# A change to a kernel

A Trainium2 kernel in raw Bass. Each change is traced through the code before it is run; then its result is given, and at the end why.

## The inputs

From the reference program:

~~~python
D_MODEL = 1024
BATCH = 1
SEQ = 512
DEPTH = 1
CHUNK = 64
N_META = 16
PAD = CHUNK - N_META
A_KDIM = 128
A_HEADS = D_MODEL // A_KDIM
A_FDIM = A_HEADS * A_KDIM
A_WIDTH = D_MODEL // 2
A_VDIM = A_WIDTH // A_HEADS
POOL_WINDOWS = (2, 4, 8, 16)
B_GROUPS = 4
B_WIDTH = D_MODEL // 2
B_GDIM = B_WIDTH // B_GROUPS
N_BRANCH = 2
SPLITS = (A_FDIM, 2 * A_FDIM, 2 * A_FDIM + A_WIDTH, 2 * A_FDIM + 2 * A_WIDTH,
          2 * A_FDIM + 2 * A_WIDTH + B_WIDTH, 2 * A_FDIM + 2 * A_WIDTH + B_WIDTH + D_MODEL)
IN_COLS = 2 * A_FDIM + 2 * A_WIDTH + B_WIDTH + N_BRANCH * D_MODEL
D_FF = ((8 * D_MODEL // 3 + 127) // 128) * 128
CONV_W = 3
EPS = 1e-6
DEPTH_2 = 2
HEAD_DIM = 64
N_Q_HEADS = 12
N_KV_HEADS_A = 4
N_MEM_HEADS = 4
N_MEM = 256
MIX_WIDTH = (N_Q_HEADS + N_MEM_HEADS) * HEAD_DIM
W_IN_A = (N_Q_HEADS + 2 * N_KV_HEADS_A + N_MEM_HEADS) * HEAD_DIM
W_IN_B = (3 * N_Q_HEADS + N_MEM_HEADS) * HEAD_DIM
WINDOW = 128
BLOCK = 128
GRID_W = 64
NA_ROWS_MAX = 8
NA_COLS = 16
def setup_inputs(seed=0):
    out = dict(first_inputs(seed))
    for name, value in second_inputs(seed + 1).items():
        if name != "x":
            out[name + "_2"] = value
    return out
def setup_inputs(seed=0):
    import zlib
    import numpy as np
    out = dict(_drawn_inputs(seed))
    spreads = {}
    factors = {'b_f': 8.0,
     'head_norm_g': 2.733,
     'conv_b': 8.0,
     'norm_mix_2': 6.479,
     'norm_ffn_2': 2.726,
     'norm_mem_2': 8.0,
     'norm_final_2': 2.875,
     'sink_a_2': 4.831}
    for name, (base, spread) in spreads.items():
        noise = np.random.default_rng([zlib.crc32(name.encode()), seed]).standard_normal(out[name].shape)
        drawn = base * np.exp(spread * noise) if base else spread * noise
        out[name] = __import__('jax').numpy.asarray(drawn.astype(out[name].dtype))
    for name, factor in factors.items():
        out[name] = (out[name] * factor).astype(out[name].dtype)
    return out
~~~

## The kernel

This version passes the check below. Parts that the changes do not touch are left out, as marked.

~~~python
from contextlib import ExitStack
import concourse.bass as bass
from concourse import mybir
from concourse.alu_op_type import AluOpType as ALU
ACT = mybir.ActivationFunctionType
AX = mybir.AxisListType
F32 = mybir.dt.float32
F32R = mybir.dt.float32r
U8 = mybir.dt.uint8
P = 128
D = 1024
KD = D // P
SEQ = 512
META = 16
T1 = META + SEQ
HALF = T1 // 2
EPS = 1e-6
# ... lines 18 to 21 left out
CHUNKS = SEQ // P
# ... lines 23 to 32 left out
GRID_R, GRID_C = 8, 64
# ... lines 34 to 36 left out
UNIT = KD * P
def columns():
    at, n = {}, 0
    for name, width in (("lb0", 8), ("lb1", 8), ("norm1", 8), ("b_f", 8), ("head_g", 4), ("pool_scale", 4),
                        ("norm2", 8), ("conv_w", 3 * FT), ("conv_b", FT), ("final_g", 8), ("mix_g", 16),
                        ("ffn_g", 16), ("mem_g", 8), ("out_g", 8), ("sink", QH)):
        at[name] = n
# ... lines 44 to 47 left out
    at, n = {}, 0
    for name, width in (("ident", P), ("ones", P), ("pair_ones", P), ("restart", T1), ("first_counts", 64),
                        ("eps", 1), ("slopes", QH)):
        at[name] = n
# ... lines 52 to 55 left out
def build(nc, t):
    pc, cc = columns(), constant_columns()
    ctx = ExitStack()
    with ctx:
        def sem(name):
            return ctx.enter_context(nc.semaphore(name))
        fixed = [(nc.sbuf_usable_end - nc.sbuf_bytes_remaining + 31) // 32 * 32]
        def sb(at, name, shape, dt=F32):
            size = 1 if dt == U8 else 4
            for n in shape[1:]:
                size *= n
            x = nc.alloc_sbuf_tensor_at(name, shape, dt, offset=at[0])
            at[0] += (size + 31) // 32 * 32
            return x
        par = sb(fixed, "par", [P, pc["all"]])
# ... lines 71 to 76 stand in the diff
        H = sb(fixed, "H", [P, KD, T1])
        z_hi = sb(fixed, "z_hi", [P, KD, T1], F32R)
        z_lo = sb(fixed, "z_lo", [P, KD, T1], F32R)
        region = fixed[0]
        at = [region]
        x_rows = sb(at, "x_rows", [P, CHUNKS, D])
        meta_rows = sb(at, "meta_rows", [META, D])
        mask_rows = sb(at, "mask_rows", [P, LEVELS * P])
        at = [region]
# ... lines 86 to 92 left out
        at = [scratch]
        sq = [sb(at, f"sq{i}", [P, T1]) for i in range(2)]
        acc = sb(at, "acc", [P, T1])
        rstd = sb(at, "rstd", [P, T1])
        sig = sb(at, "sig", [P, T1])
# ... lines 98 to 100 left out
        at = [scratch + 5 * 4 * T1]
# ... lines 102 to 104 left out
        at = [region]
        mix_hi = sb(at, "mix_hi", [P, KD, T1], F32R)
        mix_lo = sb(at, "mix_lo", [P, KD, T1], F32R)
        at = [region]
# ... lines 109 to 120 left out
        at = [scratch + 5 * 4 * T1]
# ... lines 122 to 130 left out
        at = [region]
# ... lines 132 to 137 left out
        at = [fixed[0] - 2 * 4 * KD * T1]
        ls = [sb(at, f"ls{i}", [P, 4, 3 * P]) for i in range(3)]
        bias = [sb(at, f"bias{i}", [P, GRID_R * (48 + 32 + 32)]) for i in range(3)]
# ... lines 141 to 143 left out
        at = [region]
        out_rows = sb(at, "out_rows", [P, CHUNKS, D])
        at = [scratch]
# ... lines 147 to 160 left out
        ps = [ctx.enter_context(nc.psum_tensor(f"ps{i}", [P, 2, 512], F32)) for i in range(4)]
        def out528(i):
            return ps[i][:, :, 0:HALF]
        def two(x):
            return x.rearrange("p (b n) -> p b n", b=2)
        ident = con[:, cc["ident"]:cc["ident"] + P]
        ones = con[:, cc["ones"]:cc["ones"] + P]
        pair_ones = con[:, cc["pair_ones"]:cc["pair_ones"] + P]
        restart = con[:, cc["restart"]:cc["restart"] + T1]
        eps = con[:, cc["eps"]:cc["eps"] + 1]
        def vec(name, i=0):
            return par[:, bass.ds(pc[name] + i, 1)]
# ... lines 173 to 184 left out
        ps_free = [sem(f"ps_free{i}") for i in range(2)]
# ... lines 186 to 198 left out
        class Round:
# ... lines 200 to 203 left out
            def at(self, name, count):
                return self.sems[name], count + self.base[name]
        def rounds(prefix, *counts, start={}):
            sems = stage(prefix, *counts[0])
            base, out = {n: start.get(n, 0) for n in sems}, []
            for c in counts:
                out.append(Round(sems, dict(base)))
# ... lines 211 to 217 stand in the diff
            "norm", norm_counts, norm_counts, plain, *[norm_counts] * 4, plain)
        norm_a, norm_f = (norm_a0, norm_a1), (norm_f0, norm_f1)
        ffn_counts = {"conv": 6 * FH, "sig": 2 * FH, "si": 2 * FH, "hi": 2 * FH, "lo": 2 * FH}
# ... lines 221 to 230 left out
        att_loaded, out_turned, out_copied, out_sent = (sem("att_loaded"), sem("out_turned"), sem("out_copied"),
# ... lines 232 to 234 left out
        for half in "ab":
# ... lines 236 to 242 left out
        UNITS, WIDTHS = {}, []
        for name, count, width in STREAM:
            UNITS[name] = len(WIDTHS)
            WIDTHS += [width] * count
        FREED, so_far = {}, (0, 0)
        for name, a, b in ([("qf", 8, 8), ("v", 1, 0), ("ogpin", 4, 0), ("pool", 2, 2), ("gates", 8, 8), ("oa", 2, 2),
# ... lines 249 to 255 left out
            so_far = (so_far[0] + a, so_far[1] + b)
        POOLED = tuple(1 + x for x in FREED["gates"])
        def psv(tokens, i):
            return ps[i][:, :, 0:HALF] if tokens == T1 else ps[i][:, 0, 0:tokens]
        def shaped(tokens, x):
            return two(x[:, 0:T1]) if tokens == T1 else x[:, 0:tokens]
# ... lines 262 to 275 left out
        def head_steps(eng, step):
            for h in range(3):
                step(h, h, h, 0)
            with eng.Fori(0, QH // 3 - 1) as g:
                for r in range(3):
# ... lines 281 to 286 stand in the diff
            if this == after:
                with eng.Fori(0, count) as i:
                    body(i, this)
            else:
                with eng.Fori(0, count - 1) as i:
# ... lines 292 to 394 left out
        def _(pool):
# ... lines 396 to 401 left out
            def norm_odd(s, tokens, order=None):
                for k in range(1, KD, 2):
                    pool.wait_ge(*s.at("hi", k + 1))
                    lo, z, hi = z_lo[:, k, 0:tokens], sq[k % 2][:, 0:tokens], z_hi[:, k, 0:tokens].bitcast(F32)
                    if order:
                        lo, z, hi = blocked(lo), natural(z), blocked(hi)
# ... lines 408 to 477 left out
            for l in range(2):
# ... lines 479 to 482 left out
                pool.wait_ge(ps_free[1], FREED[f"v{l}"][1] + 1)
# ... lines 484 to 486 left out
                def prepare(h, g, r):
# ... lines 488 to 490 left out
                    if l == 1:
# ... lines 492 to 503 left out
                        x.then_inc(s["bias"], 1)
# ... lines 505 to 510 left out
        def _(act):
            def split_hi(n, s, width=UNIT):
                act.wait_ge(w_loaded[s], (n - s) * 8 + 16)
                act.wait_ge(used, n + 1)
                act.activation(w_hi[s][:, 0:width], raw[s][:, 0:width], ACT.Copy).then_inc(hi_done, 1)
# ... lines 516 to 518 left out
            for k in range(KD):
                act.wait_ge(x_turned, k + 1)
                act.activation(H[:, k, META:], ps[k % 2][:, 0, :], ACT.Copy).then_inc(x_copied, 1)
            act.wait_ge(meta_turned, 1)
            act.activation(H[:, :, 0:META], ps[2][:, 0, 0:KD * META].rearrange("p (k t) -> p k t", k=KD), ACT.Copy)\
               .then_inc(x_copied, 1)
            split_hi(0, 0)
            split_hi(1, 1)
            def squares(s, tokens, x):
                for k in range(KD):
# ... lines 529 to 542 stand in the diff
                    if order:
                        hi, z = blocked(hi), natural(z)
                    act.wait_ge(*s.at("z", k + 1))
# ... lines 546 to 552 stand in the diff
                split_hi(n + 2 * h + 2, 0)
                act.wait_ge(used, n + 2 * h + 3)
                act.activation(two(sig[:, :]), out528(0), ACT.Sigmoid).then_inc(qs["sig"], 1)
                split_hi(n + 2 * h + 3, 1)
# ... lines 557 to 566 left out
            act.activation(V[:, 0:2, :], ps[0][:, :, :], ACT.Copy).then_inc(ps_free[0], 1)
            act.activation(V0[:, :], ps[2][0:META, 0, :], ACT.Copy).then_inc(vs["act"], 1)
            split_hi(n + 5, 1)
            n = UNITS["ogpin"]
            def og_step(j):
                split_hi(n + 2 * j + 2, 0)
                act.wait_ge(used, n + 2 * j + 3)
                act.activation(two(sig[:, :]), out528(0), ACT.Sigmoid).then_inc(ops["sig"], 1)
                split_hi(n + 2 * j + 3, 1)
                act.wait_ge(used, n + 2 * j + 4)
                act.activation(two(pin[:, j, PADC:]), out528(1), ACT.Copy).then_inc(ops["pin"], 1)
            with act.Fori(0, 4) as j:
                og_step(j)
            for g in range(4):
                act.wait_ge(pools["sum"], g + 1)
# ... lines 582 to 585 left out
            def head(h):
                act.wait_ge(mx["scan"], h + 1)
                act.activation(lf[:, :], qf[:, 2 * h + 1, :], ACT.Ln, scale=lbc[:, 1, bass.ds(h, 1)],
                               bias=lbc[:, 0, bass.ds(h, 1)]).then_inc(mx["ln"], 1)
# ... lines 590 to 596 left out
                act.activation(qe[:, :], A[:, META:], ACT.Exp).then_inc(mx["qe_exp"], 1)
                act.activation(dec[:, 0:3], A[:, META + P - 1:META + 3 * P:P], ACT.Exp).then_inc(mx["qe_exp"], 1)
# ... lines 599 to 614 left out
            def pair(p):
# ... lines 616 to 618 left out
                act.activation(qf[:, 4 * p, META:], ps[3][:, 0, :], ACT.Copy).then_inc(mx["o_read"], 1)
                act.activation(qf[:, 4 * p, 0:META], ps[3][:, 1, 96:96 + META], ACT.Copy).then_inc(mx["o_read"], 1)
# ... lines 621 to 624 left out
            for g in range(4):
                act.activation(z_hi[:, 4 + g, :], pin[:, g, PADC:], ACT.Copy).then_inc(oas["hi"], 1)
            act.wait_ge(mx["o_read"], 9)
            for p in range(4):
                if p >= 2:
                    act.wait_ge(oas["sum"], p - 1)
                act.activation(sq[p % 2][:, :], qf[:, 4 * p, :], ACT.Square).then_inc(oas["sq"], 1)
            for p in range(4):
                act.wait_ge(oas["sum"], p + 1)
                if p >= 2:
                    act.wait_ge(oas["inv"], p - 1)
                act.activation(two((rstd, sig)[p % 2][:, :]), out528(p % 2), ACT.Sqrt, scale=1.0 / VD, bias=eps)\
                   .then_inc(ps_free[p % 2], 1)
            for p in range(4):
                act.wait_ge(oas["z"], p + 1)
                act.activation(z_hi[:, p, :], zt[p % 2][:, :], ACT.Copy).then_inc(oas["hi"], 1)
            n = UNITS["branch"]
            with act.Fori(0, 4) as i:
                for s in range(2):
                    m = 2 * i + s
                    act.activation(gates[:, m, :], gates[:, m, :], ACT.Sigmoid).then_inc(brs["sig"], 1)
                    act.activation(gates[:, HEADS + m, :], gates[:, HEADS + m, :], ACT.Sigmoid)\
                       .then_inc(brs["sig"], 1)
                    split_hi(n + m + 2, s)
                    act.wait_ge(brs["mixed"], m + 3)
                    act.activation(mix_hi[:, m, :], zt[s][:, :], ACT.Copy).then_inc(brs["hi"], 1)
            def residual_squares(name, tokens, sems):
                n, freed = UNITS[name], FREED[name]
                def body(i, width):
                    for s in range(2):
                        m = 2 * i + s
                        if width:
                            split_hi(n + m + 2, s, width)
                        if sems:
                            act.wait_ge(ps_free[s], freed[s] + 2 + i)
# ... lines 660 to 666 stand in the diff
                for c in range(2):
                    act.activation(mem_square[:, :], mem_rows[:, c, :], ACT.Square, accum_out=mem_stat[:, 0, c:c + 1])\
                       .then_inc(mem_step, 1)
                    act.wait_ge(mem_step, c + 1)
                act.activation(mem_stat[:, 1, :], mem_stat[:, 0, :], ACT.Sqrt, scale=1.0 / D, bias=eps)\
# ... lines 672 to 678 left out
            def ffn(tag, tokens, s, norm, between=None):
                for b, half in enumerate("ab"):
                    name = f"up{tag}_{half}"
                    n = UNITS[name]
                    def body(j, width):
# ... lines 684 to 686 left out
                        if tokens == T1:
                            act.activation(two(ub[:, 2:]), out528(0), ACT.Copy).then_inc(ps_free[0], 1)
                            act.wait_ge(*s.at("conv", 3 * jj + 3))
                            act.activation(sig[:, :], cv[2][:, :], ACT.Sigmoid).then_inc(s["sig"], 1)
                        else:
                            act.activation(sig[:, 0:tokens], psv(tokens, 0), ACT.Sigmoid).then_inc(s["sig"], 1)
                        split_hi(n + 2 * j + 3, 1, width)
                        act.wait_ge(ps_free[1], FREED[name][1] + 2 + j)
                        act.activation(g_hi[:, j, 0:tokens], gv[0][:, 0:tokens], ACT.Copy).then_inc(s["hi"], 1)
# ... lines 696 to 701 left out
            def memory_keys(l, t_):
                act.wait_ge(used, n + 4 * l + t_ + 3)
                for j in range(2):
                    x = act.activation(mk[:, MH * l + 2 * t_ + j, :], ps[t_][j * HD:(j + 1) * HD, 0, 0:NMEM], ACT.Copy)
                x.then_inc(ps_free[t_], 1)
            split_hi(n + 2, 0)
# ... lines 708 to 714 stand in the diff
                    act.wait_ge(*norm_a0.at("acc", k))
                act.activation(sq[k % 2][:, 0:SEQ], h_tile(SEQ, k), ACT.Square).then_inc(norm_a0["sq"], 1)
                if k == 3:
                    split_hi(n + 4, 0)
                    split_hi(n + 5, 1)
            memory_keys(1, 0)
            split_hi(n + 6, 0)
            memory_keys(1, 1)
            split_hi(n + 7, 1)
# ... lines 724 to 730 stand in the diff
                    for s in range(2):
                        m = 2 * (first + i) + s
                        split_hi(n + m + 2, s, width)
# ... lines 734 to 743 left out
                else:
                    project(0, 3, k_heads, 0, 1.0, UNIT)
                project(0, (4, 6)[l], q_heads, QH, HD ** -0.5, WIDTHS[UNITS[f"v{l}"]])
# ... lines 747 to 758 stand in the diff
                        lo, width = span(memory, b)
                        act.activation(ls[r][:, b, lo:lo + width], ls[r][:, b, lo:lo + width], ACT.Exp,
                                       bias=neg_max[r][:, b:b + 1], accum_out=row_sum[r][:, b:b + 1])\
                           .then_inc(s["exp"], 1)
                def copy(h, memory, b):
# ... lines 764 to 766 left out
                    act.activation(pts[0][:, 0:width], ps[3][:, 0, 0:width], ACT.Copy).then_inc(s["pa"], 1)
                def step(h, r, n_, g):
# ... lines 769 to 771 left out
                    if mid:
                        memory = n_ - 1 >= QH
                        act.wait_ge(*s.at("neg", h))
                        if l == 0 and not memory:
                            act.activation(sink_exp[(r + 2) % 3][:, :], neg_max[(r + 2) % 3][:, :], ACT.Exp,
                                           bias=vec("sink", h - 1))
# ... lines 778 to 781 left out
                        exps(h - 1, (r + 2) % 3, memory, (2, 3))
                head_steps(act, step)
                for k in range(KD):
# ... lines 785 to 801 stand in the diff
            def split_lo(n, s, width=UNIT):
                dve.wait_ge(hi_done, n + 1)
                dve.tensor_tensor(w_lo[s][:, 0:width], raw[s][:, 0:width], w_hi[s][:, 0:width].bitcast(F32),
                                  ALU.subtract).then_inc(lo_done, 1)
# ... lines 806 to 813 left out
            dve.tensor_tensor(lbc[:, 0, :], lbc[:, 2, :], lbc[:, 3, :], ALU.add).then_inc(lb_step, 1)
            dve.wait_ge(lb_step, 5)
            dve.reciprocal(lbc[:, 1, :], lbc[:, 0, :]).then_inc(lb_step, 1)
            dve.wait_ge(lb_step, 6)
            dve.tensor_tensor(lbc[:, 0, :], lbc[:, 2, :], lbc[:, 1, :], ALU.mult).then_inc(lb_step, 1)
            dve.wait_ge(lb_step, 7)
            dve.tensor_scalar(lbc[:, 1, :], lbc[:, 0, :], -1.0, 1.0, ALU.mult, ALU.add).then_inc(lb_step, 1)
            dve.tensor_scalar(lbc[:, 2, :], lbc[:, 0, :], 1.0, -1.0, ALU.mult, ALU.add).then_inc(lb_step, 1)
            dve.tensor_copy(masks[:, :, :].rearrange("p a b -> p (a b)"), mask_rows[:, :]).then_inc(masks_ready, 1)
            split_lo(0, 0)
            split_lo(1, 1)
            def sum_squares(s, tokens):
                dve.memset(acc[:, 0:tokens], 0.0).then_inc(s["acc"], 1)
                for k in range(KD):
                    dve.wait_ge(*s.at("sq", k + 1))
# ... lines 829 to 843 stand in the diff
                            lo, z, hi = blocked(lo), natural(z), blocked(hi)
                        dve.wait_ge(*s.at("hi", k))
                        dve.tensor_tensor(lo, z, hi, ALU.subtract).then_inc(s["even"], 1)
            sum_squares(n1, T1)
            norm_scale(n1, T1, lambda k: H[:, k, :], lambda k: vec("norm1", k))
            n = UNITS["qf"]
            with dve.Fori(0, HEADS) as h:
                split_lo(n + 2 * h + 2, 0)
                dve.wait_ge(qs["sig"], h + 1)
                dve.tensor_tensor(two(qf[:, 2 * h, :]), out528(0), two(sig[:, :]), ALU.mult).then_inc(ps_free[0], 1)
# ... lines 854 to 862 left out
            with dve.Fori(0, 4) as j:
                split_lo(n + 2 * j + 2, 0)
                dve.wait_ge(ops["sig"], j + 1)
                dve.tensor_tensor(two(og[:, j, :]), out528(0), two(sig[:, :]), ALU.mult).then_inc(ps_free[0], 1)
# ... lines 867 to 871 left out
            def head(h):
                dve.wait_ge(mx["turn"], 10 * h + 1)
                dve.tensor_scalar(kk[:, :], qf[:, 2 * h + 1, :], lbc[:, 2, bass.ds(h, 1)], lbc[:, 1, bass.ds(h, 1)],
                                  ALU.mult, ALU.add).then_inc(mx["k"], 1)
                dve.wait_ge(mx["ln"], h + 1)
                dve.tensor_tensor_scan(A[:, :], restart, lf[:, :], 0.0, ALU.mult, ALU.add).then_inc(mx["scan"], 1)
# ... lines 878 to 992 left out
            def residual(name, tokens, sems, order=None):
                n, freed = UNITS[name], FREED[name]
                if sems:
                    dve.memset(acc[:, 0:tokens], 0.0).then_inc(sems["acc"], 1)
                def body(i, width):
                    for s in range(2):
# ... lines 999 to 1002 left out
                        tile, add = h_tile(tokens, m), psv(tokens, s)
                        if tokens == T1:
                            tile = two(tile)
                        elif order:
                            tile, add = natural(tile), blocked(add)
                        dve.tensor_tensor(tile, tile, add, ALU.add).then_inc(ps_free[s], 1)
                        if sems:
                            dve.wait_ge(*sems.at("sq", m + 1))
                            dve.wait_ge(*sems.at("acc", m + 1))
                            dve.tensor_tensor(acc[:, 0:tokens], acc[:, 0:tokens], sq[s][:, 0:tokens], ALU.add)\
                               .then_inc(sems["acc"], 1)
# ... lines 1014 to 1017 left out
            def memory_rows():
# ... lines 1019 to 1024 left out
                for k in range(KD):
                    dve.wait_ge(mem_hi, k + 1)
                    dve.scalar_tensor_tensor(mz_lo[:, k, :], turned_memory(k), vec("mem_g", k),
                                             mz_hi[:, k, :].bitcast(F32), ALU.mult, ALU.subtract).then_inc(mem_lo, 1)
            def ffn(tag, tokens, s, norm, between=None):
                for b, half in enumerate("ab"):
                    name = f"up{tag}_{half}"
                    n = UNITS[name]
                    def body(j, width):
                        jj = b * FH + j
                        split_lo(n + 2 * j + 2, 0, width)
                        if tokens == T1:
                            w = [vec("conv_w", i * FT + jj) for i in range(3)]
                            dve.wait_ge(ps_free[0], FREED[name][0] + 2 + j)
# ... lines 1039 to 1041 left out
                            dve.scalar_tensor_tensor(cv[1][:, :], ub[:, 1:1 + T1], w[1], cv[0][:, :],
                                                     ALU.mult, ALU.add).then_inc(s["conv"], 1)
                            dve.wait_ge(*s.at("conv", 3 * jj + 2))
                            dve.scalar_tensor_tensor(cv[2][:, :], ub[:, 0:T1], w[0], cv[1][:, :],
                                                     ALU.mult, ALU.add).then_inc(s["conv"], 1)
                            dve.wait_ge(*s.at("conv", 3 * jj + 3))
                            dve.wait_ge(*s.at("sig", jj + 1))
                            dve.tensor_tensor(si[:, :], cv[2][:, :], sig[:, :], ALU.mult).then_inc(s["si"], 1)
                        else:
                            dve.wait_ge(*s.at("sig", jj + 1))
# ... lines 1052 to 1057 left out
                        else:
                            dve.wait_ge(ps_free[0], FREED[name][0] + 2 + j)
# ... lines 1060 to 1065 left out
                    residual(f"down{tag}_{half}", tokens, norm if b else None)
            ffn("", T1, f1, fin, memory_rows)
            n = UNITS["mem"]
            def memory_values(l):
                dve.wait_ge(used, n + 4 * l + 6)
# ... lines 1071 to 1087 stand in the diff
                if k == 4:
                    split_lo(n + 4, 0)
                    split_lo(n + 5, 1)
                    memory_values(0)
# ... lines 1092 to 1097 left out
            def layer(l):
                norm_scale(norm_a[l], SEQ, lambda k: h_tile(SEQ, k), lambda k: vec("mix_g", KD * l + k), l)
                n = UNITS[f"qk{l}"]
                def body(i, width):
                    split_lo(n + 2 * i + 2, 0, width)
                    split_lo(n + 2 * i + 3, 1, width)
                peeled(dve, (5, 7)[l], body, UNIT, WIDTHS[UNITS[f"v{l}"]])
# ... lines 1105 to 1116 stand in the diff
                def biased(h, r, memory, b):
                    lo, width = span(memory, b)
                    out, x = ls[r][:, b, lo:lo + width], banks(r + b)[:, 0:width]
# ... lines 1120 to 1126 left out
                    else:
                        at_ = (0, 2 * P, 2 * P, 5 * P)[b]
                        dve.tensor_tensor(out, x, bias[r][:, at_:at_ + width], ALU.add).then_inc(s["ls"], 1)
# ... lines 1130 to 1139 left out
                def step(h, r, n_, g):
# ... lines 1141 to 1143 left out
                    if front:
                        dve.wait_ge(*s.at("t", 4 * h - 8))
                        if l == 1 and not memory:
                            dve.wait_ge(*s.at("bias", h + 1))
                        biased(h, r, memory, 0)
                        biased(h, r, memory, 1)
                    if back:
                        dve.wait_ge(*s.at("exp", 4 * h - 4))
                        if l == 0 and not back_memory:
                            dve.tensor_tensor(row_sum[rb][:, :], row_sum[rb][:, :], sink_exp[rb][:, :], ALU.add)\
                               .then_inc(s["sum"], 1)
                            dve.wait_ge(*s.at("sum", h - 1))
                        dve.reciprocal(rsum[rb][:, :], row_sum[rb][:, :]).then_inc(s["inv"], 1)
                        copy(h - 2, back_memory, 1)
                    if n_ >= 3:
                        dve.wait_ge(*s.at("inv", h - 2))
                        dve.wait_ge(*s.at("y", 4 * h - 8))
                        dve.tensor_tensor(y_tok[:, :, bass.ds(h * HD - 3 * HD, HD)], chunked(y_bank(r), 4),
                                          rsum[r][:, :].rearrange("p (c o) -> p c o", o=1)
                                                       .to_broadcast([P, 4, HD]), ALU.mult).then_inc(s["out"], 1)
# ... lines 1164 to 1171 left out
                    if front:
                        largest(h, r, memory, 3)
                        dve.wait_ge(*s.at("max", 4 * h + 4))
                        if l == 0 and not memory:
                            dve.tensor_scalar(neg_max[r][:, :], row_max[r][:, :], vec("sink", h), -1.0,
                                              ALU.max, ALU.mult).then_inc(s["neg"], 1)
# ... lines 1178 to 1181 left out
                for k in range(KD):
                    dve.wait_ge(*s.at("hi", k + 1))
                    dve.tensor_tensor(z_lo[:, k, 0:SEQ], ps[k % 2][:, 0, :], z_hi[:, k, 0:SEQ].bitcast(F32),
                                      ALU.subtract).then_inc(ps_free[k % 2], 1)
                residual(f"out{l}", SEQ, norm_f[l], l)
                norm_scale(norm_f[l], SEQ, lambda k: h_tile(SEQ, k), lambda k: vec("ffn_g", KD * l + k))
# ... lines 1188 to 1198 stand in the diff
            uses = [0, 0]
            def products(s, k, w0, rhs_hi, rhs_lo, outs, first, last):
                for w, rhs, a, b in ((w_hi, rhs_hi, first, False), (w_hi, rhs_lo, False, False),
                                     (w_lo, rhs_hi, False, last)):
                    for out, lo, width in outs:
# ... lines 1204 to 1213 left out
            def gemm(name, tokens, count, hi, lo, kt=KD, tile_ready=None):
                n, freed = UNITS[name], FREED[name]
                def pair(i, tile_ready):
                    for s in range(2):
                        pe.wait_ge(ps_free[s], freed[s] + 1 + i)
                        pe.wait_ge(lo_done, n + 2 * i + s + 3)
                        outs = outs528(s) if tokens == T1 else [(ps[s][:, 0, 0:tokens], 0, tokens)]
# ... lines 1221 to 1232 left out
            def z_tile(s):
                return lambda k: pe.wait_ge(*s.at(("even", "odd")[k % 2], k // 2 + 1))
            pe.wait_ge(const_loaded, 64)
            pe.wait_ge(x_loaded, 80)
            for k in range(KD):
                if k >= 2:
                    pe.wait_ge(x_copied, k - 1)
                for c in range(CHUNKS):
                    x = pe.transpose(ps[k % 2][:, 0, c * P:(c + 1) * P], x_rows[:, c, k * P:(k + 1) * P], ident)
                x.then_inc(x_turned, 1)
            for k in range(KD):
# ... lines 1244 to 1257 stand in the diff
            pe.wait_ge(ps_free[0], uses[0] + 1)
            pe.wait_ge(ps_free[1], uses[1] + 1)
            into = [(ps[0], 0, META), (ps[0], 1, META + P), (ps[1], 0, META + 2 * P), (ps[1], 1, META + 3 * P),
# ... lines 1261 to 1282 left out
            for g in range(4):
# ... lines 1284 to 1289 left out
                x.then_inc(pools["sum"], 1)
# ... lines 1291 to 1373 left out
            for p in range(4):
                pe.wait_ge(oas["sq"], p + 1)
                pe.wait_ge(ps_free[p % 2], FREED["oa"][p % 2] + 1 + p // 2)
# ... lines 1377 to 1379 left out
                x.then_inc(oas["sum"], 1)
            n = UNITS["branch"]
            pe.wait_ge(oas["lo"], 8)
            pe.wait_ge(ps_free[0], FREED["out"][0] + 1)
            pe.wait_ge(ps_free[1], FREED["out"][1] + 1)
            with pe.Fori(0, 4) as i:
                for s in range(2):
# ... lines 1387 to 1389 left out
                    for k in range(KD):
                        x = products(s, k, 0, z_hi[:, k, :], z_lo[:, k, :], outs528(2 * s + k // 4),
                                     k % 4 == 0, k % 4 == 3)
# ... lines 1393 to 1408 stand in the diff
                    if b and between:
                        between()
                    gemm(f"down{tag}_{half}", tokens, 4, g_hi, g_lo, FH,
                         lambda k: pe.wait_ge(*s.at("lo", 2 + b * FH + k)))
            def memory_turned():
                pe.wait_ge(mem_step, 6)
                for k in range(KD):
                    for c in range(2):
# ... lines 1417 to 1423 stand in the diff
            for l in range(2):
                for s in range(2):
                    pe.wait_ge(ps_free[s], freed[s] + 1 + (2 * l, l)[s])
# ... lines 1427 to 1432 left out
                for s in range(2):
                    pe.wait_ge(lo_done, n + 4 * l + s + 5)
                    for kk_ in range(4):
                        k = 4 * s + kk_
                        for zz, ww, a, b in ((mz_hi, w_hi, k == 0, False), (mz_lo, w_hi, False, False),
                                             (mz_hi, w_lo, False, k == KD - 1)):
                            for c in range(2):
                                x = pe.matmul(ps[0][:, c, 0:NMEM], zz[:, k, c * P:(c + 1) * P],
# ... lines 1441 to 1449 stand in the diff
                for half in range((1, 2)[l]):
                    for i in range(count):
                        s, m = i % 2, n + count * half + i
                        if i == 0:
                            pe.wait_ge(ps_free[0], freed[0] + 1 + half)
                            pe.wait_ge(ps_free[1], freed[1] + 1 + half)
# ... lines 1456 to 1465 left out
                pe.wait_ge(ps_free[0], FREED[f"turn{l}"][0] + 1)
                pe.wait_ge(ps_free[1], FREED[f"turn{l}"][1] + 1)
# ... lines 1468 to 1518 left out
                for k in range(KD):
                    pe.wait_ge(ps_free[k % 2], FREED[f"turn{l}"][k % 2] + 1 + k // 2)
                    for c in range(4):
                        x = pe.transpose(ps[k % 2][:, 0, c * P:(c + 1) * P], y_tok[:, c, k * P:(k + 1) * P], ident)
# ... lines 1523 to 1541 stand in the diff
    c = np.zeros((P, cc["all"]), np.float32)
    c[:, cc["ident"]:cc["ident"] + P] = np.eye(P)
    c[:, cc["ones"]:cc["ones"] + P] = 1
    c[:, cc["pair_ones"]:cc["pair_ones"] + P] = np.kron(np.eye(2), np.ones((VD, VD)))
    restart = np.ones(T1)
# ... lines 1547 to 1614 left out
~~~

## The check

Each version is built for the chip and then run in the instruction-level simulator with its race detector on. The run must end, and the outputs must be finite and agree with the reference within bounds. A version can fail by a data race, a semaphore race, a deadlock, NaN or inf, wrong values, a read of memory that it has not written, or a refusal by the build. The simulator fills memory that was never written with NaN and refuses most reads of bytes that still belong to an earlier tile.

## Change 1, to the kernel above

~~~diff
--- before.py
+++ after.py
@@ -71,6 +71,7 @@
         con = sb(fixed, "con", [P, cc["all"]])
         masks = sb(fixed, "masks", [P, LEVELS, P], U8)
         lbc = sb(fixed, "lbc", [P, 4, KD])
+        stat = sb(fixed, "stat", [P, 6, 6])
         raw = [sb(fixed, f"raw{i}", [P, SLOT]) for i in range(2)]
         w_hi = [sb(fixed, f"w_hi{i}", [P, SLOT], F32R) for i in range(2)]
         w_lo = [sb(fixed, f"w_lo{i}", [P, SLOT], F32R) for i in range(2)]
@@ -211,7 +212,7 @@
                 for n in sems:
                     base[n] += c[n]
             return out
-        norm_counts = {"sq": KD, "acc": KD + 1, "sum": 1, "root": 1, "inv": 1, "z": KD, "hi": KD, "even": KD // 2,
+        norm_counts = {"sq": KD, "acc": KD + 1, "sum": 1, "root": 1, "inv": 6, "wide": 1, "z": KD, "hi": KD, "even": KD // 2,
                        "odd": KD // 2}
         plain = {**norm_counts, "hi": 0, "even": 0, "odd": 0}
         n1, n2, fin, norm_a0, norm_f0, norm_a1, norm_f1, norm_o = rounds(
@@ -281,6 +282,8 @@
                     step(3 * g + (3 + r), r, 3, g + 1)
             for h in range(QH, AH + 3):
                 step(h, h % 3, h, h // 3)
+        def pieces(tokens):
+            return (6, T1 // 6) if tokens == T1 else (4, P)
         def h_tile(tokens, k):
             return H[:, k, :] if tokens == T1 else H[:, k, META:]
         def peeled(eng, count, body, this, after):
@@ -529,14 +532,10 @@
                     if k >= 2:
                         act.wait_ge(*s.at("acc", k))
                     act.activation(sq[k % 2][:, 0:tokens], x(k), ACT.Square).then_inc(s["sq"], 1)
-            def norm_act(s, tokens, buf):
-                act.wait_ge(*s.at("sum", 1))
-                if tokens == T1:
-                    act.activation(two(rstd[:, :]), out528(buf), ACT.Sqrt, scale=1.0 / D, bias=eps)\
-                       .then_inc(s["root"], 1)
-                else:
-                    act.activation(rstd[:, 0:tokens], ps[buf][:, 0, 0:tokens], ACT.Sqrt, scale=1.0 / D, bias=eps)\
-                       .then_inc(s["root"], 1)
+            def norm_act(s, tokens):
+                n, width = pieces(tokens)
+                act.wait_ge(*s.at("inv", 1))
+                act.activation(stat[0:width, 1, 0:n], stat[0:width, 0, 0:n], ACT.Sqrt).then_inc(s["root"], 1)
             def norm_hi(s, tokens, order=None):
                 for k in range(KD):
                     hi, z = z_hi[:, k, 0:tokens], sq[k % 2][:, 0:tokens]
@@ -546,7 +545,7 @@
                     act.activation(hi, z, ACT.Copy).then_inc(s["hi"], 1)
             act.wait_ge(x_copied, KD + 1)
             squares(n1, T1, lambda k: H[:, k, :])
-            norm_act(n1, T1, 0)
+            norm_act(n1, T1)
             norm_hi(n1, T1)
             n = UNITS["qf"]
             def qf_step(h):
@@ -660,7 +659,7 @@
                             act.activation(sq[s][:, 0:tokens], h_tile(tokens, m), ACT.Square).then_inc(sems["sq"], 1)
                 peeled(act, 4, body, WIDTHS[n], after(name, 8))
             residual_squares("out", T1, n2)
-            norm_act(n2, T1, 0)
+            norm_act(n2, T1)
             norm_hi(n2, T1)
             def memory_rows():
                 act.wait_ge(mem_loaded, 16)
@@ -708,7 +707,7 @@
             memory_keys(0, 0)
             split_hi(n + 3, 1)
             memory_keys(0, 1)
-            norm_act(fin, T1, 3)
+            norm_act(fin, T1)
             for k in range(KD):
                 act.wait_ge(*fin.at("z", k + 1))
                 if k >= 2:
@@ -724,7 +723,7 @@
             split_hi(n + 8, 0)
             split_hi(n + 9, 1)
             def layer(l):
-                norm_act(norm_a[l], SEQ, 0)
+                norm_act(norm_a[l], SEQ)
                 norm_hi(norm_a[l], SEQ, l)
                 n, freed = UNITS[f"qk{l}"], FREED[f"qk{l}"]
                 def project(i, first, into, at_, scale, width):
@@ -747,12 +746,14 @@
                 n = UNITS[f"v{l}"]
                 for half in range((1, 2)[l]):
                     count, width = ((2, KVA * HD), (4, 384))[l]
-                    for i in range(count):
+                    for i in range(count - 1):
                         m = count * half + i
                         split_hi(n + m + 2, i % 2, WIDTHS[n + m + 2])
                     act.wait_ge(used, n + count * (half + 1) + 2)
                     act.activation(v_tok[:, 0:2, half * width:(half + 1) * width], ps[0][:, :, 0:width], ACT.Copy)\
                        .then_inc(ps_free[0], 1)
+                    m = count * (half + 1) - 1
+                    split_hi(n + m + 2, 1, WIDTHS[n + m + 2])
                 s = atts[l]
                 def exps(h, r, memory, blocks):
                     for b in blocks:
@@ -785,17 +786,19 @@
                     act.wait_ge(*s.at("turned", k + 1))
                     act.activation(z_hi[:, k, 0:SEQ], ps[k % 2][:, 0, :], ACT.Copy).then_inc(s["hi"], 1)
                 residual_squares(f"out{l}", SEQ, norm_f[l])
-                norm_act(norm_f[l], SEQ, 0)
+                norm_act(norm_f[l], SEQ)
                 norm_hi(norm_f[l], SEQ)
                 ffn(str(l), SEQ, ffn2[l], (norm_a1, norm_o)[l])
             layer(0)
             layer(1)
-            norm_act(norm_o, SEQ, 0)
+            norm_act(norm_o, SEQ)
             act.wait_ge(out_turned, 1)
-            for c in range(CHUNKS):
+            for c in range(CHUNKS - 1):
                 act.activation(out_rows[:, c, 0:D // 2], ps[c][:, 0, :], ACT.Copy)
             act.wait_ge(out_turned, 2)
             for c in range(CHUNKS):
+                if c == 3:
+                    act.activation(out_rows[:, c, 0:D // 2], ps[c][:, 0, :], ACT.Copy)
                 act.activation(out_rows[:, c, D // 2:], ps[c][:, 1, :], ACT.Copy).then_inc(out_copied, 1)
         @block.vector
         def _(dve):
@@ -829,15 +832,29 @@
                     dve.wait_ge(*s.at("acc", k + 1))
                     dve.tensor_tensor(acc[:, 0:tokens], acc[:, 0:tokens], sq[k % 2][:, 0:tokens], ALU.add)\
                        .then_inc(s["acc"], 1)
+            def norm_inverse(s, tokens):
+                n, width = pieces(tokens)
+                v, root, y, yy, f, better = (stat[0:width, i, 0:n] for i in range(6))
+                dve.wait_ge(*s.at("sum", 1))
+                dve.tensor_scalar(v, ps[2][0:width, 0, 0:n], 1.0 / D, EPS, ALU.mult, ALU.add).then_inc(s["inv"], 1)
+                dve.wait_ge(*s.at("root", 1))
+                dve.reciprocal(y, root).then_inc(s["inv"], 1)
+                dve.wait_ge(*s.at("inv", 2))
+                dve.tensor_tensor(yy, y, y, ALU.mult).then_inc(s["inv"], 1)
+                dve.wait_ge(*s.at("inv", 3))
+                dve.tensor_tensor(f, yy, v, ALU.mult).then_inc(s["inv"], 1)
+                dve.wait_ge(*s.at("inv", 4))
+                dve.tensor_scalar(f, f, -0.5, 1.5, ALU.mult, ALU.add).then_inc(s["inv"], 1)
+                dve.wait_ge(*s.at("inv", 5))
+                dve.tensor_tensor(better, y, f, ALU.mult).then_inc(s["inv"], 1)
+                dve.wait_ge(*s.at("wide", 1))
             def norm_scale(s, tokens, x, g, order=None):
-                dve.wait_ge(*s.at("root", 1))
-                dve.reciprocal(acc[:, 0:tokens], rstd[:, 0:tokens]).then_inc(s["inv"], 1)
-                dve.wait_ge(*s.at("inv", 1))
+                norm_inverse(s, tokens)
                 for k in range(KD):
                     if k >= 2:
                         dve.wait_ge(*s.at(("even", "odd")[k % 2], k // 2))
-                    dve.scalar_tensor_tensor(sq[k % 2][:, 0:tokens], x(k), g(k), acc[:, 0:tokens],
-                                             ALU.mult, ALU.mult).then_inc(s["z"], 1)
+                    dve.scalar_tensor_tensor(shaped(tokens, sq[k % 2]), two(x(k)) if tokens == T1 else x(k), g(k),
+                                             psv(tokens, 3), ALU.mult, ALU.mult).then_inc(s["z"], 1)
                     if k % 2:
                         lo, z, hi = z_lo[:, k - 1, 0:tokens], sq[0][:, 0:tokens], z_hi[:, k - 1, 0:tokens].bitcast(F32)
                         if order:
@@ -1071,17 +1088,15 @@
                 dve.tensor_copy(mv[:, 2 * l:2 * l + 2, :], ps[0][:, :, 0:NMEM]).then_inc(ps_free[0], 1)
             split_lo(n + 2, 0)
             split_lo(n + 3, 1)
-            dve.wait_ge(*fin.at("root", 1))
-            dve.reciprocal(sig[:, :], rstd[:, :]).then_inc(fin["inv"], 1)
+            norm_inverse(fin, T1)
             dve.memset(acc[:, 0:SEQ], 0.0).then_inc(norm_a0["acc"], 1)
-            dve.wait_ge(*fin.at("inv", 1))
             def add_square(k):
                 dve.wait_ge(*norm_a0.at("sq", k + 1))
                 dve.wait_ge(*norm_a0.at("acc", k + 1))
                 dve.tensor_tensor(acc[:, 0:SEQ], acc[:, 0:SEQ], sq[k % 2][:, 0:SEQ], ALU.add)\
                    .then_inc(norm_a0["acc"], 1)
             for k in range(KD):
-                dve.scalar_tensor_tensor(h_tile(SEQ, k), h_tile(SEQ, k), vec("final_g", k), sig[:, META:],
+                dve.scalar_tensor_tensor(two(H[:, k, :]), two(H[:, k, :]), vec("final_g", k), out528(3),
                                          ALU.mult, ALU.mult).then_inc(fin["z"], 1)
                 if k >= 1:
                     add_square(k - 1)
@@ -1105,12 +1120,14 @@
                 n = UNITS[f"v{l}"]
                 for half in range((1, 2)[l]):
                     count, width = ((2, KVA * HD), (4, 384))[l]
-                    for i in range(count):
+                    for i in range(count - 1):
                         m = count * half + i
                         split_lo(n + m + 2, i % 2, WIDTHS[n + m + 2])
                     dve.wait_ge(used, n + count * (half + 1) + 2)
                     dve.tensor_copy(v_tok[:, 2:4, half * width:(half + 1) * width], ps[1][:, :, 0:width])\
                        .then_inc(ps_free[1], 1)
+                    m = count * (half + 1) - 1
+                    split_lo(n + m + 2, 1, WIDTHS[n + m + 2])
                 s = atts[l]
                 if l == 0:
                     dve.wait_ge(att_loaded, 16)
@@ -1188,11 +1205,9 @@
                 ffn(str(l), SEQ, ffn2[l], (norm_a1, norm_o)[l])
             layer(0)
             layer(1)
-            dve.wait_ge(*norm_o.at("root", 1))
-            dve.reciprocal(acc[:, 0:SEQ], rstd[:, 0:SEQ]).then_inc(norm_o["inv"], 1)
-            dve.wait_ge(*norm_o.at("inv", 1))
+            norm_inverse(norm_o, SEQ)
             for k in range(KD):
-                dve.scalar_tensor_tensor(h_tile(SEQ, k), h_tile(SEQ, k), vec("out_g", k), acc[:, 0:SEQ],
+                dve.scalar_tensor_tensor(h_tile(SEQ, k), h_tile(SEQ, k), vec("out_g", k), psv(SEQ, 3),
                                          ALU.mult, ALU.mult).then_inc(norm_o["z"], 1)
         @block.tensor
         def _(pe):
@@ -1244,14 +1259,24 @@
                 x = pe.transpose(ps[2][:, 0, k * META:(k + 1) * META], meta_rows[:, k * P:(k + 1) * P],
                                  ident[0:META, 0:META])
             x.then_inc(meta_turned, 1)
-            def norm_sum(s, tokens, buf):
+            def norm_sum(s, tokens):
+                n, width = pieces(tokens)
                 pe.wait_ge(*s.at("acc", KD + 1))
-                for b in range(2):
-                    x = pe.matmul(ps[buf][:, b, 0:HALF], ones, acc[:, b * HALF:(b + 1) * HALF], start=True, stop=True)
+                for c in range(n):
+                    x = pe.matmul(ps[2][0:width, 0, c:c + 1], acc[:, c * width:(c + 1) * width], ones[:, 0:1],
+                                  start=True, stop=True)
                 x.then_inc(s["sum"], 1)
+            def norm_spread(s, tokens):
+                n, width = pieces(tokens)
+                pe.wait_ge(*s.at("inv", 6))
+                for c in range(n):
+                    b, lo = divmod(c * width, HALF) if tokens == T1 else (0, c * width)
+                    x = pe.matmul(ps[3][:, b, lo:lo + width], stat[0:width, 5, c:c + 1].to_broadcast([width, P]),
+                                  ident[0:width, 0:width], start=True, stop=True)
+                x.then_inc(s["wide"], 1)
             pe.wait_ge(x_copied, KD + 1)
-            norm_sum(n1, T1, 0)
-            pe.wait_ge(*n1.at("root", 1))
+            norm_sum(n1, T1)
+            norm_spread(n1, T1)
             gemm("qf", T1, HEADS, z_hi, z_lo, KD, z_tile(n1))
             uses = [HEADS, HEADS]
             n = UNITS["v"]
@@ -1393,16 +1418,6 @@
                     x.then_inc(used, 1)
             pe.wait_ge(brs["lo"], 10)
             gemm("out", T1, 4, mix_hi, mix_lo)
-            def norm_after(s, free, tokens):
-                pe.wait_ge(*s.at("acc", KD + 1))
-                pe.wait_ge(ps_free[0], free + 1)
-                if tokens == T1:
-                    outs = [(ps[0][:, b, 0:HALF], acc[:, b * HALF:(b + 1) * HALF]) for b in range(2)]
-                else:
-                    outs = [(ps[0][:, 0, 0:tokens], acc[:, 0:tokens])]
-                for out, x in outs:
-                    x = pe.matmul(out, ones, x, start=True, stop=True)
-                x.then_inc(s["sum"], 1)
             def ffn(tag, tokens, s, norm, between=None):
                 for b, half in enumerate("ab"):
                     gemm(f"up{tag}_{half}", tokens, FH, z_hi, z_lo, KD, None if b else z_tile(norm))
@@ -1417,7 +1432,8 @@
                         x = pe.transpose(turned_memory(k)[:, c * P:(c + 1) * P], mem_rows[:, c, k * P:(k + 1) * P],
                                          ident)
                 x.then_inc(mem_turned, 1)
-            norm_after(n2, FREED["up_a"][0], T1)
+            norm_sum(n2, T1)
+            norm_spread(n2, T1)
             ffn("", T1, f1, n2, memory_turned)
             n, freed = UNITS["mem"], FREED["mem"]
             pe.wait_ge(mem_lo, KD)
@@ -1441,9 +1457,11 @@
                                               ww[s][:, kk_ * NMEM:(kk_ + 1) * NMEM], start=a, stop=b)
                     x.then_inc(used, 1)
                 if l == 0:
-                    norm_sum(fin, T1, 3)
+                    norm_sum(fin, T1)
+                    norm_spread(fin, T1)
             def layer(l):
-                norm_after(norm_a[l], FREED[f"qk{l}"][0], SEQ)
+                norm_sum(norm_a[l], SEQ)
+                norm_spread(norm_a[l], SEQ)
                 gemm(f"qk{l}", SEQ, (5, 7)[l], z_hi, z_lo, KD, z_tile(norm_a[l]))
                 n, freed = UNITS[f"v{l}"], FREED[f"v{l}"]
                 count, kt, width = ((2, 4, KVA * HD), (4, 2, 384))[l]
@@ -1523,19 +1541,28 @@
                     x.then_inc(s["turned"], 1)
                 pe.wait_ge(ps_free[1], FREED[f"out{l}"][1] + 1)
                 gemm(f"out{l}", SEQ, 4, z_hi, z_lo)
-                norm_after(norm_f[l], FREED[f"up{l}_a"][0], SEQ)
+                norm_sum(norm_f[l], SEQ)
+                norm_spread(norm_f[l], SEQ)
                 ffn(str(l), SEQ, ffn2[l], norm_f[l])
             layer(0)
             layer(1)
+            pe.wait_ge(ps_free[0], so_far[0] + 1)
             pe.wait_ge(ps_free[1], so_far[1] + 1)
-            norm_after(norm_o, so_far[0], SEQ)
+            norm_sum(norm_o, SEQ)
+            norm_spread(norm_o, SEQ)
+            def out_turn(c, k):
+                return pe.transpose(ps[c][:, k // 4, k % 4 * P:(k % 4 + 1) * P],
+                                    H[:, k, META + c * P:META + (c + 1) * P], ident)
             for k in range(KD):
                 pe.wait_ge(*norm_o.at("z", k + 1))
                 for c in range(CHUNKS):
-                    x = pe.transpose(ps[c][:, k // 4, k % 4 * P:(k % 4 + 1) * P],
-                                     H[:, k, META + c * P:META + (c + 1) * P], ident)
-                if k % 4 == 3:
+                    if c < 3 or k >= 4:
+                        x = out_turn(c, k)
+                if k == 3:
                     x.then_inc(out_turned, 1)
+            for k in range(4):
+                x = out_turn(3, k)
+            x.then_inc(out_turned, 1)
 def constants():
     import numpy as np
     cc = constant_columns()
~~~

### Trace

1. Hunks in order.
- `stat` [P,6,6] F32: 144 bytes, 160 with rounding, in the fixed area.
- `norm_counts`: "inv" becomes 6, "wide" 1 is new.
- `pieces`: (6, 88) or (4, 128).
- ACT `norm_act`: Sqrt of `stat` row 0 into row 1; callers lose the buffer argument.
- ACT v copies: the last `split_hi` moves behind the copy.
- ACT output: c=3, bank 0 is copied after `out_turned` 2.
- DVE: `norm_inverse` is new; `norm_scale`, fin and norm_o multiply by `ps[3]`; the v copy moves as on ACT.
- PE: `norm_sum` into `ps[2]`, `norm_spread` into `ps[3]`; `norm_after` removed with its `ps_free[0]` wait; n1's "root" wait removed; output transposes reordered.

2. Shapes of the sum. T1: c=0 takes `acc[:, 0:88]` as stationary [128,88] and `ones[:, 0:1]` as moving, giving [88,1] in column 0. c=3 takes 264:352, c=5 takes 440:528. SEQ takes 4 pieces of 128. Each `start=True` clears the bank's written bits. Does that lose earlier columns? The Trainium skill's PSUM page says only bits are cleared, not data, and no column is accumulated onto later. The six columns survive.

3. Shapes of the spread. Stationary is `stat[0:88, 5, c:c+1]` broadcast to [88,128], moving is the 88x88 identity, so out[m,j] = stat[j]. `divmod(c*88, 264)` gives (0,0), (0,88), (0,176), (1,0), (1,88), (1,176). No piece crosses a bank. SEQ fills bank 0 at 0,128,256,384. These match `psv(tokens, 3)` in both cases. All stationary and moving operands are F32 in SBUF.

4. Arithmetic. v = sum/D + EPS, root = sqrt(v), y = 1/root, yy = y², f = yy·v, then 1.5 − 0.5f, better = y·f. This is one Newton step towards 1/sqrt(v). ACT no longer adds eps, and v already has it. Values agree with the old norm or improve on it.

5. Waits inside `norm_inverse`. v increments inv to 1; ACT waits inv 1, then root 1. y makes 2, yy waits 2 and makes 3, f waits 3 and makes 4, the in-place f waits 4 and makes 5, better waits 5 and makes 6. PE waits 6. f also reads v, ordered by inv 1, root 1, then y. Six increments match the constant; `plain` inherits 6 and 1, and fin and norm_o both call `norm_inverse`, so every round's base is right.

6. Reuse of `stat` in the next round. Row 0 was read by ACT (root waited) and by f (inv 4 waited). Row 1 is rewritten only after next inv 1, past this round's reciprocal. Row 5 is read by PE, and `wide` is waited before DVE goes on. No unordered reuse.

7. `norm_scale` operands: in0 H in SBUF, in1 `ps[3]`, one PSUM tensor input, as VectorE allows. T1 shapes are all [P,2,264]; SEQ shapes are 512 wide. Output `sq` is SBUF.

8. n1: `ps[2]` held the meta transposes, read by ACT, and PE waits `x_copied` KD+1 = 9 first. The root wait protected `ps[0]`, no longer used by the norm; `ps[0]` and `ps[1]` transposes are covered by the same 9. The gemm also waits for z tiles.

9. n2: `ps[2]` and `ps[3]` were last written in branch. PE passed `brs["lo"]` 10 before the out gemm, and acc 9 of n2 comes after the DVE reads. The lost `ps_free[0]` wait guarded `ps[0]`, which gemm "up_a" still guards itself with `freed[s] + 1 + i`. Is `ps[3]` still being read when `memory_turned` writes? up_a required even 4 and odd 4, hence all eight z. Closed.

10. fin: are `ps[2]`, `ps[3]` free? PE passed `mem_lo` KD, which each follows `mem_hi`, so both readers of the turned memory are done. Could it deadlock? PE needs inv 6, from DVE after `split_lo(n+2)` and `split_lo(n+3)`, both already needed by the values of l=0. ACT reaches `norm_act(fin)` after `memory_keys(0, 1)`, whose matmuls precede `norm_sum` on PE. `memory_values(0)` is at k=4, after the spread, and PE's l=1 follows. No cycle. fin now also scales meta columns 0:16 of H; later printed steps read only `META:`.

11. `acc`: the memset for norm_a0 comes after `norm_inverse(fin)`, which waited sum 1, so PE has read `acc`. In the layers the residual memset follows a `norm_inverse` in the same way.

12. norm_a and norm_f: norm_a0's acc 9 lies behind `add_square(7)`, behind all eight fin z, so `ps[3]` is read out. norm_f: `ps[2]` and `ps[3]` served attention; the `y_tok` transposes depend on the last y reads, and acc 9 lies further on. Some attention lines are left out, but the printed chain pushes these reads before the sum.

13. v hunk, l=0: count 2, half 0. i=0 splits unit n+2; then used n+4; copy; then unit n+3 into slot 1, whose own wait is used n+4. l=1, half 1: m=7, unit n+9, wait used n+10, the same value as the copy's. Count 4 makes the last slot i%2 = 1. DVE matches, hi before lo. The copies need only PE's finished units, so nothing blocks.

14. Output. DVE reads `ps[3]` bank 0 until z 8. PE for k=0..3 writes c=0..2 only; for k=4..7 it writes c=3 in bank 1. Bank 0 of `ps[3]` is written after z 8. `ps[2]` bank 0 was read before inv 6. First increment at k=3, c=2; second after the last transpose of c=3, so MATMULs complete in order per the Trainium skill's tensor page. ACT copies c=0..2 bank 0 after 1 while PE fills bank 1. c=3 bank 0 is copied just before the fourth `out_copied` increment; ACT's queue is strict FIFO. `ps_free[0]` and `ps_free[1]` are waited before the norm, protecting both tiles.

15. Growth of 160 bytes and one more semaphore: totals cannot be formed from the printed lines.

16. Weighing. The riskiest new access is PE's transposes into `ps[3]` while DVE still multiplies from it; `if c < 3 or k >= 4` and the z 8 wait close it. The longer PE–DVE–ACT handshake shows no cycle. The expected result is a pass, with remaining doubt in unseen aliases and space.

Verdict before the run: it passes the check (chance of passing: 87 in 100).

### Result

The version passed the check.

## Why change 1 passed

A near version failed with a data race:

~~~text
PsumBankConflict: PSUM bank conflict (core 0): PE WRITE(ps3) and the earlier DVE READ(ps3) both use PSUM bank 6, partitions 0-31, and nothing orders them: the earlier instruction is DVE instruction #1646 and engine PE is only synchronized with DVE instructions through #1639.
[cut]
~~~

From that version to this one:

~~~diff
--- before.py
+++ after.py
@@ -794,8 +794,10 @@
             norm_act(norm_o, SEQ)
             act.wait_ge(out_turned, 1)
-            for c in range(CHUNKS):
+            for c in range(CHUNKS - 1):
                 act.activation(out_rows[:, c, 0:D // 2], ps[c][:, 0, :], ACT.Copy)
             act.wait_ge(out_turned, 2)
             for c in range(CHUNKS):
+                if c == 3:
+                    act.activation(out_rows[:, c, 0:D // 2], ps[c][:, 0, :], ACT.Copy)
                 act.activation(out_rows[:, c, D // 2:], ps[c][:, 1, :], ACT.Copy).then_inc(out_copied, 1)
         @block.vector
@@ -1549,11 +1551,17 @@
             norm_sum(norm_o, SEQ)
             norm_spread(norm_o, SEQ)
+            def out_turn(c, k):
+                return pe.transpose(ps[c][:, k // 4, k % 4 * P:(k % 4 + 1) * P],
+                                    H[:, k, META + c * P:META + (c + 1) * P], ident)
             for k in range(KD):
                 pe.wait_ge(*norm_o.at("z", k + 1))
                 for c in range(CHUNKS):
-                    x = pe.transpose(ps[c][:, k // 4, k % 4 * P:(k % 4 + 1) * P],
-                                     H[:, k, META + c * P:META + (c + 1) * P], ident)
-                if k % 4 == 3:
+                    if c < 3 or k >= 4:
+                        x = out_turn(c, k)
+                if k == 3:
                     x.then_inc(out_turned, 1)
+            for k in range(4):
+                x = out_turn(3, k)
+            x.then_inc(out_turned, 1)
 def constants():
     import numpy as np
~~~

The easiest place to break is the output stage. `norm_spread` leaves the inverse norm in `ps[3]` bank 0, and DVE reads it through `psv(SEQ, 3)` in all eight final multiplies, one `norm_o["z"]` increment each. PE starts its output transposes at z 1, and c = 3 also targets `ps[3]`, in bank 0 for k below 4.

The guard `if c < 3 or k >= 4` sends those four transposes to the last loop, after the wait for z 8. Until then c = 3 writes only bank 1. ACT copies that half of `ps[3]` only after `out_turned` reaches 2, so it does not read too early.

The near version lacked the guard. Its message names a PE write and a DVE read of ps3 in bank 6, with PE synchronized through #1639 while the read is #1646. The gap of seven fits z 1 against the eighth multiply; that pairing is likely, since the message does not print the statements. With four two-bank tensors, bank 6 is likely `ps[3]` bank 0.

The rule is in the message: two engines on one bank and the same partitions must be ordered. The Trainium skill's PSUM page agrees: such an overlap raises `PSUM_COLLISION` and can give wrong data. This version's behaviour on a chip: not run.

The trace in hindsight. The forecast was right. Step 14 decided it, and step 16 named the same access and guard: bank 0 of `ps[3]` is written by c = 3 only after z 8. Recounted: six `inv` increments, 9 for `acc`, pieces of 88 columns with starts (0,0) to (1,176), and v waits of n+4 and n+10 all hold. Step 9 on `memory_turned` and step 12 on attention rested partly on left-out lines, and step 15 left the space total open; the pass settles these for the build and simulator.

To carry over. When a norm's broadcast factor stays in PSUM through a loop of multiplies, check that PE work released by an early count of that loop does not write the same bank before the last multiply has been waited for.
